# Sparse-attention softmax: mask and relative bias moved from PE accumulation to a Pool-built table, with masked logits and normalisation on DVE

A Trainium2 kernel in raw Bass, reviewed for correctness before it was run.

## The reference

~~~python
import math
import jax, jax.numpy as jnp
from jax import lax
import numpy as np
D_MODEL = 1024
BATCH = 1
SEQ = 512
DEPTH = 2
DEC_BATCH = 1
DEC_SEQ = 64
PAST_LEN = 256
CHUNK = 64
Q_BLOCK = 128
H_A = 8
HD_A = 64
W_A = H_A * HD_A
H_B = 8
HD_B = 64
W_B = H_B * HD_B
H_IDX = 8
D_IDX = 64
MAX_SELECT = 256
N_BUCKETS = 32
MAX_DISTANCE = 128
LN_EPS = 1e-5
ALPHA = (2 * DEPTH) ** 0.25
BETA = (8 * DEPTH) ** -0.25
SB_SCALE = HD_A ** -0.5
ATT_SCALE = HD_B ** -0.5
SPLIT_SIZES = (W_A, W_A, W_A, W_A, W_B, HD_B, HD_B, W_B, H_IDX * D_IDX, D_IDX, H_IDX, D_MODEL, D_MODEL)
D_IN = 4 * W_A + 2 * W_B + 2 * HD_B + H_IDX * D_IDX + D_IDX + H_IDX + 2 * D_MODEL
kernel_name = 'stickbreak_dsa_hybrid_stream_step'
def layer_norm(x, g, b):
    xf = x.astype(jnp.float32)
    mu = jnp.mean(xf, axis=-1, keepdims=True)
    var = jnp.mean(jnp.square(xf - mu), axis=-1, keepdims=True)
    return ((xf - mu) * lax.rsqrt(var + LN_EPS) * g + b).astype(x.dtype)
def t5_bucket(rel):
    half = N_BUCKETS // 2
    max_exact = half // 2
    n = jnp.abs(rel)
    n_f = jnp.maximum(n, 1).astype(jnp.float32)
    large = max_exact + (jnp.log(n_f / max_exact) / math.log(MAX_DISTANCE / max_exact)
                         * (half - max_exact)).astype(jnp.int32)
    large = jnp.minimum(large, half - 1)
    return jnp.where(rel > 0, half, 0) + jnp.where(n < max_exact, n, large)
def stick_breaking(q, k, v, q_pos, k_pos):
    z = jnp.einsum('bthd,bshd->bhts', q, k).astype(jnp.float32) * SB_SCALE
    before = k_pos[None, :] < q_pos[:, None]
    log_keep = jnp.where(before, jax.nn.log_sigmoid(-z), 0.0)
    later = lax.cumsum(log_keep, axis=3, reverse=True) - log_keep
    a = jnp.where(before, jnp.exp(jax.nn.log_sigmoid(z) + later), 0.0)
    return jnp.einsum('bhts,bshd->bthd', a.astype(v.dtype), v)
def sparse_attention(q, k, v, q_idx, w_idx, k_idx, q_pos, k_pos, rel_bias, n_select):
    admissible = (k_pos[None, :] // CHUNK) <= (q_pos[:, None] // CHUNK)
    head_scores = jax.nn.relu(jnp.einsum('bthi,bsi->bths', q_idx, k_idx).astype(jnp.float32))
    index_score = jnp.einsum('bth,bths->bts', w_idx.astype(jnp.float32), head_scores)
    index_score = jnp.where(admissible[None], index_score, -jnp.inf)
    _, sel = lax.top_k(index_score, n_select)
    sel_pos = k_pos[sel]
    valid = (sel_pos // CHUNK) <= (q_pos[None, :, None] // CHUNK)
    gather = jax.vmap(lambda rows, idx: rows[idx])
    k_sel = gather(k, sel)
    v_sel = gather(v, sel)
    logits = jnp.einsum('bthd,btkd->bhtk', q, k_sel).astype(jnp.float32) * ATT_SCALE
    bias = rel_bias[t5_bucket(sel_pos - q_pos[None, :, None])]
    logits = logits + jnp.moveaxis(bias, 3, 1).astype(jnp.float32)
    logits = jnp.where(valid[:, None], logits, -jnp.inf)
    p = jax.nn.softmax(logits, axis=-1)
    return jnp.einsum('bhtk,btkd->bthd', p.astype(v.dtype), v_sel)
def _to_blocks(a):
    b, t = a.shape[:2]
    return jnp.moveaxis(a.reshape(b, t // Q_BLOCK, Q_BLOCK, *a.shape[2:]), 1, 0)
def _from_blocks(a):
    a = jnp.moveaxis(a, 0, 1)
    return a.reshape(a.shape[0], a.shape[1] * a.shape[2], *a.shape[3:])
def _blockwise(fn, q_arrays, q_pos):
    xs = tuple(_to_blocks(a) for a in q_arrays) + (q_pos.reshape(-1, Q_BLOCK),)
    return _from_blocks(lax.map(lambda args: fn(*args), xs))
def _split_points():
    return [int(c) for c in np.cumsum(SPLIT_SIZES)[:-1]]
def trunk_layer(x, past, q_pos, k_pos, blocked, n_select, w_in, b_in, w_pa, w_pb, w_out, ln_g, ln_b, rel_bias):
    b, t, _ = x.shape
    proj = x @ w_in + b_in
    (q_a, k_a, v_a, g_a, q_b, k_b, v_b, g_b, q_i, k_i, w_i, r_a, r_b) = jnp.split(proj, _split_points(), axis=-1)
    q_a = q_a.reshape(b, t, H_A, HD_A)
    k_a = k_a.reshape(b, t, H_A, HD_A)
    v_a = v_a.reshape(b, t, H_A, HD_A)
    q_b = q_b.reshape(b, t, H_B, HD_B)
    q_i = q_i.reshape(b, t, H_IDX, D_IDX)
    new_rows = (k_a, v_a, k_b, v_b, k_i)
    if past is not None:
        k_a, v_a, k_b, v_b, k_i = (jnp.concatenate([p, n], axis=1) for p, n in zip(past, new_rows))
    if blocked:
        y_a = _blockwise(lambda qa, qp: stick_breaking(qa, k_a, v_a, qp, k_pos), (q_a,), q_pos)
        y_b = _blockwise(lambda qb, qi, wi, qp: sparse_attention(qb, k_b, v_b, qi, wi, k_i, qp, k_pos, rel_bias, n_select),
                         (q_b, q_i, w_i), q_pos)
    else:
        y_a = stick_breaking(q_a, k_a, v_a, q_pos, k_pos)
        y_b = sparse_attention(q_b, k_b, v_b, q_i, w_i, k_i, q_pos, k_pos, rel_bias, n_select)
    y_a = y_a.reshape(b, t, W_A) * jax.nn.silu(g_a)
    y_b = y_b.reshape(b, t, W_B) * jax.nn.silu(g_b)
    merged = jax.nn.sigmoid(r_a) * (y_a @ w_pa) + jax.nn.sigmoid(r_b) * (y_b @ w_pb)
    x = layer_norm(ALPHA * x + merged @ w_out, ln_g, ln_b)
    return x, new_rows
def setup_inputs(seed: int = 0) -> dict:
    key = jax.random.key(seed)
    ks = jax.random.split(key, 18)
    nrm = jax.random.normal
    f32 = jnp.float32
    col_scale = jnp.concatenate([jnp.full((n,), s, f32) for n, s in zip(
        SPLIT_SIZES, (1.0, 1.0, BETA, 1.0, 1.0, 1.0, BETA, 1.0, 1.0, 1.0, 1.0, 1.0, 1.0))])
    return {
        'x_prompt': nrm(ks[0], (BATCH, SEQ, D_MODEL), f32),
        'x_sample': nrm(ks[1], (DEC_BATCH, DEC_SEQ, D_MODEL), f32),
        'cache_sb_k': nrm(ks[2], (DEPTH, DEC_BATCH, PAST_LEN, H_A, HD_A), f32),
        'cache_sb_v': BETA * nrm(ks[3], (DEPTH, DEC_BATCH, PAST_LEN, H_A, HD_A), f32),
        'cache_dsa_k': nrm(ks[4], (DEPTH, DEC_BATCH, PAST_LEN, HD_B), f32),
        'cache_dsa_v': BETA * nrm(ks[5], (DEPTH, DEC_BATCH, PAST_LEN, HD_B), f32),
        'cache_idx_k': nrm(ks[6], (DEPTH, DEC_BATCH, PAST_LEN, D_IDX), f32),
        'ln_in_g': 1.0 + 0.02 * nrm(ks[7], (D_MODEL,), f32),
        'ln_in_b': 0.02 * nrm(ks[8], (D_MODEL,), f32),
        'w_in': nrm(ks[9], (DEPTH, D_MODEL, D_IN), f32) * (D_MODEL ** -0.5) * col_scale,
        'b_in': 0.02 * nrm(ks[10], (DEPTH, D_IN), f32),
        'w_proj_a': nrm(ks[11], (DEPTH, W_A, D_MODEL), f32) * (W_A ** -0.5),
        'w_proj_b': nrm(ks[12], (DEPTH, W_B, D_MODEL), f32) * (W_B ** -0.5),
        'w_out': nrm(ks[13], (DEPTH, D_MODEL, D_MODEL), f32) * (D_MODEL ** -0.5) * BETA,
        'ln_g': 1.0 + 0.02 * nrm(ks[14], (DEPTH, D_MODEL), f32),
        'ln_b': 0.02 * nrm(ks[15], (DEPTH, D_MODEL), f32),
        'rel_bias': 0.2 * nrm(ks[16], (N_BUCKETS, H_B), f32),
    }
def reference(x_prompt, x_sample, cache_sb_k, cache_sb_v, cache_dsa_k, cache_dsa_v, cache_idx_k,
              ln_in_g, ln_in_b, w_in, b_in, w_proj_a, w_proj_b, w_out, ln_g, ln_b, rel_bias):
    seq = x_prompt.shape[1]
    dec_seq = x_sample.shape[1]
    past_len = cache_sb_k.shape[2]
    pos_prompt = jnp.arange(seq, dtype=jnp.int32)
    pos_keys_s = jnp.arange(past_len + dec_seq, dtype=jnp.int32)
    pos_query_s = pos_keys_s[past_len:]
    n_sel_prompt = min(MAX_SELECT, seq // 4)
    n_sel_sample = min(MAX_SELECT, (past_len + dec_seq) // 4)
    hp = layer_norm(x_prompt, ln_in_g, ln_in_b)
    hs = layer_norm(x_sample, ln_in_g, ln_in_b)
    rows_p, rows_s = [], []
    for layer in range(DEPTH):
        weights = (w_in[layer], b_in[layer], w_proj_a[layer], w_proj_b[layer], w_out[layer],
                   ln_g[layer], ln_b[layer], rel_bias)
        hp, new_p = trunk_layer(hp, None, pos_prompt, pos_prompt, True, n_sel_prompt, *weights)
        past = (cache_sb_k[layer], cache_sb_v[layer], cache_dsa_k[layer], cache_dsa_v[layer], cache_idx_k[layer])
        hs, new_s = trunk_layer(hs, past, pos_query_s, pos_keys_s, False, n_sel_sample, *weights)
        rows_p.append(new_p)
        rows_s.append(new_s)
    new_sb_k_p, new_sb_v_p, new_dsa_k_p, new_dsa_v_p, new_idx_k_p = (jnp.stack(r) for r in zip(*rows_p))
    new_sb_k_s, new_sb_v_s, new_dsa_k_s, new_dsa_v_s, new_idx_k_s = (jnp.stack(r) for r in zip(*rows_s))
    return (hp, hs, new_sb_k_p, new_sb_v_p, new_dsa_k_p, new_dsa_v_p, new_idx_k_p,
            new_sb_k_s, new_sb_v_s, new_dsa_k_s, new_dsa_v_s, new_idx_k_s)
_drawn_inputs = setup_inputs
def setup_inputs(seed=0):
    import zlib
    import numpy as np
    out = dict(_drawn_inputs(seed))
    spreads = {}
    factors = {'cache_sb_k': 8.0,
     'cache_sb_v': 8.0,
     'cache_dsa_k': 5.506,
     'cache_dsa_v': 4.447,
     'cache_idx_k': 4.958,
     'ln_in_g': 2.79,
     'ln_in_b': 2.923,
     'w_proj_b': 3.886,
     'rel_bias': 8.0}
    for name, (base, spread) in spreads.items():
        noise = np.random.default_rng([zlib.crc32(name.encode()), seed]).standard_normal(out[name].shape)
        drawn = base * np.exp(spread * noise) if base else spread * noise
        out[name] = __import__('jax').numpy.asarray(drawn.astype(out[name].dtype))
    for name, factor in factors.items():
        out[name] = (out[name] * factor).astype(out[name].dtype)
    return out
~~~

## The kernel before

This version passed the check below.

Parts that the change does not touch are left out, as marked.

~~~python
import numpy as np
import concourse.bass as bass
from concourse import mybir
from contextlib import ExitStack
D = 1024
DEPTH = 2
SEQ = 512
DEC = 64
PAST = 256
TOK = DEC + SEQ
KEYS = PAST + TOK
NH = 8
HD = 64
W = NH * HD
D_IN = 4 * W + 2 * W + 2 * HD + W + HD + NH + 2 * D
CHUNK = 64
ALPHA = (2 * DEPTH) ** 0.25
LN_EPS = 1e-5
SCALE = HD ** -0.5
N_BUCKETS = 32
MAX_DISTANCE = 128
K8 = D // 128
HALF = TOK // 2
PAIRS = NH // 2
NEG = -1.0e30
TAKEN = -3.4e38
BARRED = -3.3e38
TAKEN_BELOW = -3.35e38
SP_CLAMP = 40.0
SEL_PROMPT = min(256, SEQ // 4)
SEL_SAMPLE = min(256, (PAST + DEC) // 4)
REL = 384
C_QA, C_KA, C_VA, C_GA = 0, W, 2 * W, 3 * W
C_QB = 4 * W
C_KB = C_QB + W
C_GB = C_KB + 2 * HD
C_QI = C_GB + W
C_KI = C_QI + W
C_RA = C_KI + HD + NH
C_RB = C_RA + D
UNITS = ([("KI", 0)] + [("QI", m) for m in range(4)] + [("KV", 0)]
# ... lines 42 to 44 left out
NU = len(UNITS)
U = {x: n for n, x in enumerate(UNITS)}
N_WO = U[("WO", 0)]
CHUNKS = ([("KI", 0, 1), ("QI", 0, 2), ("QI", 1, 2), ("KV", 0, 1)]
# ... lines 49 to 51 left out
NC = len(CHUNKS)
assert NC % 2 == 0 and NU % 2 == 0
FIRST_UNIT = [sum(c[2] for c in CHUNKS[:n]) for n in range(NC + 1)]
DMAS = [2 if c[0] == "PR" else 1 for c in CHUNKS]
SLOT_DMAS = [sum(DMAS[n] for n in range(s, NC, 2)) for s in range(2)]
CHUNK_OF = [n for n, c in enumerate(CHUNKS) for _ in range(c[2])]
def arrived_at(c):
    return sum(DMAS[n] for n in range(c % 2, c + 1, 2))
GROUP = []
for _k, _m in UNITS[:N_WO]:
    GROUP.append(GROUP[-1] + (2 if UNITS[len(GROUP) - 1][0] == "PR" else 1) if GROUP else 0)
NG = GROUP[-1] + 2
# ... lines 64 to 68 left out
BIAS_COL = {"QA": 0, "KA": 4, "VA": 8, "GA": 12, "QB": 16, "KV": 20, "GB": 21, "QI": 25, "KI": 29, "RA": 30, "RB": 38}
NBIAS = 46
TILES = [(0, DEC)] + [(DEC + 128 * i, 128) for i in range(4)]
PROMPT_I = [3, 2, 1]
IDX = [("p", i) for i in PROMPT_I] + [("s", 0)]
N_IDX = len(IDX)
BT_ORDER = IDX + [("p", 0)]
N_B = len(BT_ORDER) * NH
def tile_of(kind, i):
    if kind == "s":
        return 0, 0, DEC, 0, PAST + DEC, 0, 0
    at = sum(128 * (j + 1) for j in range(i))
    return i + 1, DEC + 128 * i, 128, PAST + DEC, 128 * (i + 1), 320 + at - 128, 320 + at
N_SC = 320 + 256 + 384 + 512
N_MASK = 320 + 128 + 256 + 384 + 512
TR = [("KV", 0)] + [("KA", m) for m in range(4)] + [("VA", m) for m in range(4)]
TR_AFTER = {U[x] + 1: j for j, x in enumerate(TR)}
N_TR = len(TR)
A_BLOCKS = [3, 2, 1, 0]
SP_AT = {3: 0, 2: 256, 1: 768, 0: 1536}
def build(nc, A, outs):
    f32, f32r, bf16 = mybir.dt.float32, mybir.dt.float32r, mybir.dt.bfloat16
    ALU, ACT, AX = mybir.AluOpType, mybir.ActivationFunctionType, mybir.AxisListType
    (y_prompt, y_sample, sbk_p, sbv_p, dk_p, dv_p, ik_p, sbk_s, sbv_s, dk_s, dv_s, ik_s) = outs
    scratch = nc.dram_tensor("rel_bias_rows", [128, NH, REL], f32, kind="Internal").ap()
    ctx = ExitStack()
    with ctx:
        def sb(name, shape, dt):
            return ctx.enter_context(nc.sbuf_tensor(name, shape, dt))
        def sem(name):
            return ctx.enter_context(nc.semaphore(name))
# ... lines 100 to 104 left out
        w_lo = [sb(f"w_lo{s}", [128, 1024], f32r) for s in range(2)]
        qy = sb("qy", [128, 8, TOK], f32)
        bias_near = sb("bias_near", [128, NH, 256], f32)
        mask = sb("mask", [128, N_MASK], bf16)
        const = sb("const", [128, 5, 128], f32)
        ident_b = sb("ident_b", [128, 128], bf16)
        causal_b = sb("causal_b", [128, 128], bf16)
        bias_all = sb("bias_all", [128, DEPTH * NBIAS], f32)
        bias = sb("bias", [128, NBIAS], f32)
        bias_q = sb("bias_q", [128, 8], f32)
        ki_nat = sb("ki_nat", [128, 5, HD + NH], f32)
        kv_nat = sb("kv_nat", [128, 7, 128], f32)
        stage = sb("stage", [128, 2, 640], f32)
        top8 = sb("top8", [128, 2, 8], f32)
        neg_max = sb("neg_max", [128, 4], f32)
        row_sum = sb("row_sum", [128, 4], f32)
        row_inv = sb("row_inv", [128, 4], f32)
        stats = sb("stats", [128, 5, 24], f32)
        mean_var = sb("mean_var", [128, 5, 2], f32)
        std = sb("std", [128, 5], f32)
        rstd = sb("rstd", [128, 5], f32)
        shift = sb("shift", [128, 5], f32)
        one_eps = sb("one_eps", [128, 2], f32)
        REGION = 2 * 8 * TOK * 2
        with nc.sbuf_tensor("attn", [128, REGION], f32) as attn:
            pass
        late_y_hi = sb("late_y_hi", [128, 8, TOK], f32r)
        late_y_lo = sb("late_y_lo", [128, 8, TOK], f32r)
        late_m_hi = sb("late_m_hi", [128, 8, TOK], f32r)
        late_m_lo = sb("late_m_lo", [128, 8, TOK], f32r)
        def view(at, *shape):
            n = int(np.prod(shape))
            assert at + n <= REGION, (at, n)
# ... lines 138 to 144 left out
        o_v = o_kt + PAIRS * KEYS
        o_x = o_v + 7 * W
        q_diag = view(o_qd, PAIRS, 2, TOK)
        past_a = view(o_qd, 2, W)
        past_b = view(o_qd + 2 * W, 2, 128)
        past_i = view(o_qd + 2 * W + 256, 2, 128)
        kT_a = view(o_kt, PAIRS, KEYS)
        v_a = view(o_v, 7, W)
        relu = view(o_v, 3, 512)
        kb2 = view(o_x, 2, KEYS)
        ki2 = view(o_x + 2 * KEYS, 2, KEYS)
        score = view(o_x + 4 * KEYS, N_SC)
        tmp_T = view(o_x + 4 * KEYS + N_SC, 2, TOK)
        prob = view(o_x + 2 * KEYS, 4, 512)
        prob_T = view(o_x + 2 * KEYS + 2048, 4, 512)
        e_buf = view(o_x, 2, 2, 512)
        sp_buf = view(o_x + 2048, 2560)
        a_buf = view(o_x + 2048 + 2560, 2, 2, 512)
        sp_sample = stage[:, 0, 0:384]
        rows = view(0, NH, REL)
        rel_in = view(NH * REL, NH)
        onehot = view(NH * REL + 64, REL)
        rel_wide = view(NH * REL + 64 + REL, NH, 128)
        bias_rows = view(NH * REL + 64 + REL + NH * 128, 128)
        ident, neg_tri, neg_one, causal_f, admit_f = (const[:, n, :] for n in range(5))
        gb = qy[:, 0:4, :].rearrange("p m t -> p (m t)")[:, 0:2 * D].rearrange("p (a n) -> p a n", a=2)
        ps = ctx.enter_context(nc.psum_tensor("ps", [128, 8, 512], f32))
        s_const = sem("const_arrived")
        s_const_b = sem("const_cast")
        s_rel = sem("rel_arrived")
        s_relw = sem("rel_widened")
# ... lines 176 to 196 left out
        s_zero = sem("zeros_written")
        s_grp = sem("dense_group_done")
        s_ev = sem("dense_evacuated")
        s_pr = sem("merged_ready")
        s_dup = sem("keys_duplicated")
        s_kin = sem("ki_transposed")
        s_kinev = sem("ki_nat_ready")
        s_is = sem("index_scores_done")
        s_relu = sem("relu_ready")
        s_acc = sem("score_accumulated")
        s_top = sem("top_step")
        s_mask = sem("mask_ready")
        s_tr = sem("token_major_in_psum")
        s_trev = sem("token_major_ready")
        s_lg = sem("logits_done")
        s_mx = sem("row_max_ready")
        s_ex = sem("exp_done")
        s_ri = sem("row_inv_ready")
        s_pn = sem("prob_ready")
        s_pt = sem("prob_transposed")
        s_ptev = sem("prob_T_ready")
        s_pv = sem("yb_done")
        s_yb = sem("yb_evacuated")
        s_z = sem("z_done")
        s_min = sem("z_clamped")
        s_e = sem("exp_z_ready")
        s_ln = sem("log_ready")
        s_sp = sem("softplus_ready")
        s_lw = sem("log_weights_done")
        s_aw = sem("weights_ready")
        s_av = sem("ya_done")
# ... lines 228 to 245 left out
        s_out = sem("outputs_stored")
        s_passed_sp, s_passed_pe, s_passed_dve, s_passed_pool = (sem(f"waits_passed_{e}")
                                                                 for e in ("sp", "pe", "dve", "pool"))
        s_kv_st = sem("kv_stored")
# ... lines 250 to 296 left out
        def _(sp):
# ... lines 298 to 314 left out
            sp.dma_start(bias_near[:, :, :],
                         bass.AP(scratch.tensor, 127, [[NH * REL - 1, 128], [REL, NH], [1, 256]])).then_inc(s_bn, 16)
            with sp.Fori(0, DEPTH) as L:
                for c in range(NC):
# ... lines 319 to 322 left out
        def _(pe):
# ... lines 324 to 331 left out
            nb = DEPTH * NBIAS
            nc.tensor.transpose(ps[:, 0, 0:nb], bias_rows[0:nb, :], ident[0:nb, 0:nb]).then_inc(s_biasT, 1)
            with pe.Fori(0, DEPTH) as L:
                def wait_evacuated(g):
# ... lines 336 to 404 left out
                for ti, (kind, i) in enumerate(IDX):
                    tt, t0, n, k0, nk, _, _ = tile_of(kind, i)
                    for h in range(NH):
                        s = NH * ti + h
                        if s >= 4:
                            pe.wait_ge(s_relu, L * NH * N_IDX + s - 3)
                        mm(ps[0:n, 4 + s % 4, 0:nk], qy[:, h // 2, t0:t0 + n], ki2[:, h % 2, k0:k0 + nk],
                           start=True, stop=True).then_inc(s_is, 1)
                pe.wait_ge(s_relu, L * NH * N_IDX + NH * N_IDX)
                def to_token_major(j):
                    kind, m = TR[j]
# ... lines 416 to 424 left out
                    last.then_inc(s_tr, 1)
                for u in range(5, U[("GA", 0)]):
                    dense(u)
                    if u in TR_AFTER:
                        to_token_major(TR_AFTER[u])
                to_token_major(N_TR - 1)
                pe.wait_ge(s_trev, L * N_TR + N_TR)
                pe.wait_ge(s_ev, L * (N_WO - 8) + U[("GA", 0)])
                pe.wait_ge(s_bn, 16)
                pe.wait_ge(s_dup, L * 64 + 64)
                pe.wait_ge(s_zero, L * 6 + 6)
                def logits(s):
                    ti, h = divmod(s, NH)
                    kind, i = BT_ORDER[ti]
                    tt, t0, n, k0, nk, _, mk = tile_of(kind, i)
                    if h == 0:
                        pe.wait_ge(s_mask, L * N_IDX + min(ti + 1, N_IDX))
                    if s >= 4:
                        pe.wait_ge(s_ex, L * N_B + s - 3)
                    out = ps[0:n, s % 4, :]
                    mm(out[:, 0:nk], qy[:, 4 + h // 2, t0:t0 + n], kb2[:, h % 2, k0:k0 + nk], start=True, stop=False)
                    mm(out[:, 0:nk], ident_b[0:n, 0:n], mask[0:n, mk:mk + nk], start=False, stop=True)
                    if kind == "s":
                        near, bn = (PAST - 128, nk), bias_near[0:n, h, 0:128 + DEC]
                    elif i == 0:
                        near, bn = (0, nk), bias_near[:, h, 128:256]
                    else:
                        near, bn = (nk - 256, nk), bias_near[:, h, :]
                    mm(out[:, near[0]:near[1]], ident[0:n, 0:n], bn, start=False, stop=True,
                       skip_group_check=True).then_inc(s_lg, 1)
                def transpose_probs(s):
                    ti, h = divmod(s, NH)
                    _, _, n, _, nk, _, _ = tile_of(*BT_ORDER[ti])
                    wait_apart(pe, s_passed_pe, s_pn, L * N_B + s + 1)
                    if s >= 2:
                        wait_apart(pe, s_passed_pe, s_ptev, L * N_B + s - 1)
                    for b in range((nk + 127) // 128):
                        kn = min(128, nk - 128 * b)
                        last = nc.tensor.transpose(ps[0:kn, 4 + s % 2, n * b:n * b + n],
                                                   prob[0:n, s % 4, 128 * b:128 * b + kn], ident[0:n, 0:n])
                    last.then_inc(s_pt, 1)
                def weigh_values(p):
                    ti, m = divmod(p, PAIRS)
                    kind, i = BT_ORDER[ti]
                    _, _, n, _, nk, _, _ = tile_of(kind, i)
                    pe.wait_ge(s_ptev, L * N_B + 2 * p + 2)
                    if p >= 2:
                        pe.wait_ge(s_yb, L * (N_B // 2) + p - 1)
                    nb = (nk + 127) // 128
                    for b in range(nb):
# ... lines 475 to 481 left out
                for s in range(N_B + 6):
# ... lines 483 to 486 left out
                    if s >= 6 and s % 2 == 0:
                        weigh_values((s - 6) // 2)
                pe.wait_ge(s_yb, L * (N_B // 2) + N_B // 2)
                def stick_z(q):
                    m, r = divmod(q, 5)
# ... lines 492 to 589 left out
        def _(act):
# ... lines 591 to 607 left out
            with act.Fori(0, DEPTH) as L:
# ... lines 609 to 620 left out
                def evacuate(u):
# ... lines 622 to 626 left out
                    src = ps[0:rows_in, 2 * (g % 2):2 * (g % 2) + 2, 0:HALF]
                    def put(dst, func=ACT.Identity, b=None, scale=1.0, s=src):
                        return act_f(dst.rearrange("p (a n) -> p a n", a=2), s, func,
                                     bias=bias[0:rows_in, col:col + 1] if b is None else b, scale=scale)
# ... lines 631 to 671 left out
                for t, (t0, n) in enumerate(TILES):
                    for kk in range(2):
                        i = 2 * t + kk
                        act.wait_ge(s_xt, L * 10 + i + 1)
                        act_f(xT_hi[:, 4 * kk:4 * kk + 4, t0:t0 + n],
                              ps[:, 4 + i % 4, 0:4 * n].rearrange("p (k n) -> p k n", k=4), ACT.Copy).then_inc(s_xhi, 1)
                act_f(bias[:, :], bias_all[:, bass.ds(L * NBIAS, NBIAS)], ACT.Copy).then_inc(s_biasq, 1)
                act.wait_ge(s_biasq, L * 3 + 1)
                act_f(bias_q[:, 0:4], bias[:, 0:4], ACT.Copy, scale=SCALE).then_inc(s_biasq, 1)
                act_f(bias_q[:, 4:8], bias[:, 16:20], ACT.Copy, scale=SCALE).then_inc(s_biasq, 1)
                act.wait_ge(s_biasq, L * 3 + 3)
                evacuate(0)
# ... lines 684 to 686 left out
                act.wait_ge(s_kin, L + 1)
                act_f(ki_nat[:, :, :], ps[:, 4, 0:360].rearrange("p (t c) -> p t c", t=5), ACT.Copy).then_inc(s_kinev, 1)
                for u in range(2, 5):
                    evacuate(u)
# ... lines 691 to 694 left out
                    for bank, dst in ((4, ki2), (5, kb2)):
                        for hh in range(2):
                            p = slice(64 * hh, 64 * hh + 64)
                            act_f(dst[p, hh, 0:PAST], ps[p, bank, 0:PAST], ACT.Copy).then_inc(s_pastev, 1)
                    act_f(kT_a[:, :, 0:PAST], ps[:, 6:8, :].rearrange("p a (b n) -> p (a b) n", b=2),
                          ACT.Copy).then_inc(s_pastev, 1)
                for ti, (kind, i) in enumerate(IDX):
                    _, _, n, _, nk, _, _ = tile_of(kind, i)
                    for h in range(NH):
                        s = NH * ti + h
                        act.wait_ge(s_is, L * NH * N_IDX + s + 1)
                        if s >= 3:
                            act.wait_ge(s_acc, L * NH * N_IDX + s - 2)
                        act_f(relu[0:n, s % 3, 0:nk], ps[0:n, 4 + s % 4, 0:nk], ACT.Relu).then_inc(s_relu, 1)
                def token_major(j):
                    kind, m = TR[j]
# ... lines 711 to 718 left out
                    else:
                        if m == 0:
                            act.wait_ge(s_acc, L * NH * N_IDX + NH * N_IDX)
                        dst = v_a[:, 0:5, 128 * m:128 * m + 128]
                    act_f(dst, src, ACT.Copy).then_inc(s_trev, 1)
                for u in range(5, U[("GA", 0)]):
                    evacuate(u)
                    head(u + 2)
                    if u in TR_AFTER:
                        token_major(TR_AFTER[u])
                token_major(N_TR - 1)
                def exp_row(s):
                    ti, h = divmod(s, NH)
                    _, _, n, _, nk, _, _ = tile_of(*BT_ORDER[ti])
                    act.wait_ge(s_mx, L * N_B + s + 1)
                    if s >= 4:
                        act.wait_ge(s_pt, L * N_B + s - 3)
                        act.wait_ge(s_ri, L * N_B + s - 3)
                    act_f(prob[0:n, s % 4, 0:nk], ps[0:n, s % 4, 0:nk], ACT.Exp, bias=neg_max[0:n, s % 4:s % 4 + 1],
                          accum_out=row_sum[0:n, s % 4:s % 4 + 1]).then_inc(s_ex, 1)
                def move_probs(s):
                    ti, h = divmod(s, NH)
                    _, _, n, _, nk, _, _ = tile_of(*BT_ORDER[ti])
                    act.wait_ge(s_pt, L * N_B + s + 1)
                    if s >= 4:
                        act.wait_ge(s_pv, L * (N_B // 2) + (s - 4) // 2 + 1)
                    full = nk // 128
                    last = act_f(prob_T[:, s % 4, 0:n * full], ps[:, 4 + s % 2, 0:n * full], ACT.Copy)
                    if nk % 128:
                        last = act_f(prob_T[0:nk % 128, s % 4, n * full:n * full + n],
                                     ps[0:nk % 128, 4 + s % 2, n * full:n * full + n], ACT.Copy)
                    last.then_inc(s_ptev, 1)
                act.preload_act_table_set("natural_log_exp_and_others")
                act.wait_ge(s_mask, L * N_IDX + N_IDX)
                for s in range(N_B + 3):
                    if s < N_B:
# ... lines 755 to 761 left out
                def log_term(q):
# ... lines 763 to 768 left out
                    for i, v in enumerate(views):
                        at = L * 6 * PAIRS + 6 * m + r + i + 1
                        act.wait_ge(s_min, at)
                        act_f(v, v, ACT.Exp).then_inc(s_e, 1)
                        act.wait_ge(s_e, at)
                        act_f(v, v, ACT.Ln, bias=one_eps[0:v.shape[0], 0:1]).then_inc(s_ln, 1)
                def weights(q):
                    m, r = divmod(q, 5)
# ... lines 777 to 798 left out
                for u in range(U[("RA", 0)], N_WO):
# ... lines 800 to 803 left out
                    if kind == "PR":
                        act.wait_ge(s_pr, L * 8 + m + 1)
                        act_f(late_m_hi[:, m, :], qy[:, sig_slot("RA", m), :], ACT.Copy).then_inc(s_mhi, 1)
                for u in range(N_WO, NU - 2):
                    head(u + 2)
                norm_steps((L + 1) * 5)
        @block.vector
        def _(dve):
# ... lines 812 to 816 left out
            dve.wait_ge(s_const, 16)
            v.tensor_copy(ident_b[:, :], ident).then_inc(s_const_b, 1)
            v.tensor_copy(causal_b[:, :], causal_f).then_inc(s_const_b, 1)
            v.tensor_copy(mask[:, 320:448], admit_f).then_inc(s_const_b, 1)
            dve.wait_ge(s_const_b, 6)
            dve.wait_ge(s_rel, 32)
            for h in range(NH):
                v.tensor_scalar(rel_wide[0:N_BUCKETS, h, :], neg_one[0:N_BUCKETS, :], -1.0,
                                rel_in[0:N_BUCKETS, h:h + 1], ALU.mult, ALU.mult).then_inc(s_relw, 1)
            def norm_stats(t, n):
                v.bn_stats(stats[:, t, 6 * n:6 * n + 6], x_nat[:, t, 256 * n:256 * n + 256]).then_inc(s_bnst, 1)
            def layer_norm(done):
                for t in range(7):
                    if t < 5:
                        wait_apart(dve, s_passed_dve, s_bnst, 4 * done + 16 + t)
                        v.bn_aggr(mean_var[:, t, :], stats[:, t, :]).then_inc(s_mv, 1)
                    if 1 <= t < 6:
                        k = t - 1
                        dve.wait_ge(s_std, done + k + 1)
                        v.reciprocal(rstd[:, k:k + 1], std[:, k:k + 1]).then_inc(s_rstd, 1)
                        dve.wait_ge(s_rstd, done + k + 1)
                        v.tensor_scalar(shift[:, k:k + 1], mean_var[:, k, 0:1], rstd[:, k:k + 1], -1.0,
                                        ALU.mult, ALU.mult).then_inc(s_shift, 1)
                    if t >= 2:
                        k = t - 2
                        dve.wait_ge(s_norm, done + k + 1)
                        v.tensor_tensor(x_nat[:, k, :], x_nat[:, k, :], gb[:, 0, :], ALU.mult).then_inc(s_scaled, 1)
                        dve.wait_ge(s_scaled, done + k + 1)
                        v.tensor_tensor(x_nat[:, k, 0:512], x_nat[:, k, 0:512], gb[:, 1, 0:512],
                                        ALU.add).then_inc(s_x0, 1)
            dve.wait_ge(s_xin, 32)
            dve.wait_ge(s_gb_in, 32)
# ... lines 849 to 852 left out
            with dve.Fori(0, DEPTH) as L:
# ... lines 854 to 869 left out
                N_TOP = 2 * (3 * (SEL_PROMPT // 8) + SEL_SAMPLE // 8) + 3
                def accumulate(ti):
                    kind, i = IDX[ti]
                    tt, _, n, _, nk, sc, _ = tile_of(kind, i)
                    acc = score[0:n, sc:sc + nk]
                    for h in range(NH):
                        s = NH * ti + h
                        dve.wait_ge(s_relu, L * NH * N_IDX + s + 1)
                        w = ki_nat[0:n, tt, HD + h:HD + h + 1]
                        if h == 0:
                            v.tensor_scalar(acc, relu[0:n, s % 3, 0:nk], w, None, ALU.mult).then_inc(s_acc, 1)
                        else:
                            dve.wait_ge(s_acc, L * NH * N_IDX + s)
                            v.scalar_tensor_tensor(acc, relu[0:n, s % 3, 0:nk], w, acc, ALU.mult,
                                                   ALU.add).then_inc(s_acc, 1)
                for ti in range(N_IDX):
                    accumulate(ti)
                dve.wait_ge(s_acc, L * NH * N_IDX + NH * N_IDX)
                for ti, (kind, i) in enumerate(IDX):
                    tt, _, n, _, nk, sc, mk = tile_of(kind, i)
                    acc = score[0:n, sc:sc + nk]
                    if kind == "p":
                        v.memset(score[0:CHUNK, sc + nk - CHUNK:sc + nk], BARRED).then_inc(s_top, 1)
                        n_top += 1
                        wait_apart(dve, s_passed_dve, s_top, L * N_TOP + n_top)
                    for r in range((SEL_PROMPT if kind == "p" else SEL_SAMPLE) // 8):
                        v.max(top8[0:n, r % 2, :], acc).then_inc(s_top, 1)
                        n_top += 1
                        wait_apart(dve, s_passed_dve, s_top, L * N_TOP + n_top)
                        v.match_replace(acc, top8[0:n, r % 2, :], acc, TAKEN).then_inc(s_top, 1)
                        n_top += 1
                        wait_apart(dve, s_passed_dve, s_top, L * N_TOP + n_top)
                    v.tensor_scalar(mask[0:n, mk:mk + nk], acc, TAKEN_BELOW, NEG, ALU.is_gt,
                                    ALU.mult).then_inc(s_mask, 1)
                assert n_top == N_TOP
                def row_max(s):
                    ti, h = divmod(s, NH)
                    _, _, n, _, nk, _, _ = tile_of(*BT_ORDER[ti])
                    dve.wait_ge(s_lg, L * N_B + s + 1)
                    v.tensor_reduce(neg_max[0:n, s % 4:s % 4 + 1], ps[0:n, s % 4, 0:nk], AX.X, ALU.max,
                                    negate=True).then_inc(s_mx, 1)
                def inverse(s):
                    ti, h = divmod(s, NH)
                    _, _, n, _, nk, _, _ = tile_of(*BT_ORDER[ti])
                    dve.wait_ge(s_ex, L * N_B + s + 1)
                    if s >= 4:
                        dve.wait_ge(s_pn, L * N_B + s - 3)
                    v.reciprocal(row_inv[0:n, s % 4:s % 4 + 1], row_sum[0:n, s % 4:s % 4 + 1]).then_inc(s_ri, 1)
                def yb_out(p):
                    ti, m = divmod(p, PAIRS)
                    _, t0, n, _, _, _, _ = tile_of(*BT_ORDER[ti])
                    dve.wait_ge(s_pv, L * (N_B // 2) + p + 1)
                    v.tensor_copy(qy[:, m, t0:t0 + n], ps[:, 6 + p % 2, 0:n]).then_inc(s_yb, 1)
                for s in range(N_B + 7):
                    if s < N_B:
                        row_max(s)
                    if 1 <= s < N_B + 1:
                        inverse(s - 1)
                    if s >= 7 and s % 2 == 1:
                        yb_out((s - 7) // 2)
                nq = 5 * PAIRS
                def z_views(q):
                    r = q % 5
                    if r < 4:
                        i = A_BLOCKS[r]
                        n = SEQ - 128 * i
                        return [(ps[:, 2 * (q % 3):2 * (q % 3) + 2, 0:n], e_buf[:, q % 2, :, 0:n],
                                 sp_buf[:, SP_AT[i]:SP_AT[i] + 2 * n].rearrange("p (a n) -> p a n", a=2))]
                    return [(ps[0:p, 2 * (q % 3), a:b], e_buf[0:p, q % 2, 0, a:b], sp_sample[0:p, a:b])
                            for p, a, b in ((128, 0, 256), (DEC, 256, 384))]
                def clamp(q):
                    m, r = divmod(q, 5)
                    dve.wait_ge(s_z, L * nq + q + 1)
                    for z, e, _ in z_views(q):
                        v.tensor_scalar(e, z, SP_CLAMP, None, ALU.min).then_inc(s_min, 1)
                def softplus(q):
                    m, r = divmod(q, 5)
# ... lines 947 to 952 left out
                    for i, (z, e, sp_) in enumerate(z_views(q)):
                        dve.wait_ge(s_ln, L * 6 * PAIRS + 6 * m + r + i + 1)
                        v.tensor_tensor(sp_, z, e, ALU.max).then_inc(s_sp, 1)
                def ya_out(m, which):
                    dve.wait_ge(s_av, L * nq + 5 * m + (4 if which == 0 else 5))
                    if which == 0:
                        v.tensor_copy(qy[:, 4 + m, DEC:TOK], ps[:, 6, :]).then_inc(s_ya, 1)
                    else:
                        v.tensor_copy(qy[:, 4 + m, 0:DEC], ps[:, 7, 0:DEC]).then_inc(s_ya, 1)
                for q in range(nq + 4):
                    if 1 <= q < nq + 1:
# ... lines 964 to 973 left out
                for i in range(8):
                    u = U[("GA", 0)] + i
                    dve.wait_ge(s_ev, L * (N_WO - 8) + act_evacs(u) + 1)
                    y = qy[:, y_row(i), :]
                    v.tensor_tensor(y, y, stage[:, i % 2, 0:TOK], ALU.mult).then_inc(s_gate, 1)
                for m in range(8):
                    u = U[("PR", m)]
                    dve.wait_ge(s_ev, L * (N_WO - 8) + act_evacs(u))
                    for i, kind in enumerate(("RA", "RB")):
                        g = GROUP[u] + i
                        dve.wait_ge(s_grp, L * NG + g + 1)
                        sg = qy[:, sig_slot(kind, m), :].rearrange("p (a n) -> p a n", a=2)
                        v.tensor_tensor(sg, sg, ps[:, 2 * (g % 2):2 * (g % 2) + 2, 0:HALF], ALU.mult).then_inc(s_mul, 1)
                    dve.wait_ge(s_mul, L * 16 + 2 * m + 2)
                    a, b = qy[:, sig_slot("RA", m), :], qy[:, sig_slot("RB", m), :]
                    v.tensor_tensor(a, a, b, ALU.add).then_inc(s_pr, 1)
                for n in range(4):
                    for t, (t0, nt) in enumerate(TILES):
                        dve.wait_ge(s_wo, L * 40 + 10 * n + 5 + t + 2)
                        xs = x_nat[0:nt, t, 256 * n:256 * n + 256]
                        v.scalar_tensor_tensor(xs, xs, ALPHA, ps[0:nt, (5 * n + t) % 8, 0:256], ALU.mult,
                                               ALU.add).then_inc(s_res, 1)
                        if t >= 1:
                            dve.wait_ge(s_res, L * 20 + 5 * n + t)
# ... lines 998 to 1003 left out
        def _(pool):
            g = nc.gpsimd
            for t in range(5):
                pool.wait_ge(s_scaled, t + 1)
                g.tensor_tensor(x_nat[:, t, 512:D], x_nat[:, t, 512:D], gb[:, 1, 512:D], ALU.add).then_inc(s_x, 1)
            pool.sem_inc(s_lo, 1)
            with pool.Fori(0, DEPTH) as L:
                def rest(u):
                    pool.wait_ge(s_hi, L * NU + u + 1)
                    src, hi, lo = unit_views(u)
                    g.tensor_tensor(lo, src, hi.bitcast(f32), ALU.subtract).then_inc(s_lo, 1)
                rest(0)
                rest(1)
                pool.wait_ge(s_reld, 16)
                pool.wait_ge(s_biasT, 1)
                pool.wait_ge(s_wo, L * 40 + 1)
                LS = bass.ds(L, 1)
                for dst, src in ((past_i, A["cache_idx_k"]), (past_b, A["cache_dsa_k"])):
# ... lines 1022 to 1030 left out
                def duplicate(unit, slot, dst):
                    wait_apart(pool, s_passed_pool, s_ev, L * (N_WO - 8) + act_evacs(unit) + 1)
                    for hh in range(2):
                        g.dma_start(dst[64 * hh:64 * hh + 64, hh, PAST:KEYS], tmp_T[0:64, slot, :]).then_inc(s_dup, 16)
                duplicate(U[("KI", 0)], 0, ki2)
                rest(2)
                rest(3)
                wait_apart(pool, s_passed_pool, s_kinev, L + 1)
                g.dma_start(ik_s[LS, 0].rearrange("o t d -> (o t) d"), ki_nat[0:DEC, 0, 0:HD]).then_inc(s_ki_st, 16)
                g.dma_start(ik_p[LS, 0].rearrange("o (t p) d -> p (o t) d", p=128), ki_nat[:, 1:5, 0:HD]).then_inc(s_ki_st, 16)
                def store(j):
                    wait_apart(pool, s_passed_pool, s_trev, L * N_TR + j + 1)
                    kind, m = TR[j]
                    if kind == "KV":
# ... lines 1045 to 1051 left out
                        g.dma_start(sbk_s[LS, 0, :, 2 * m:2 * m + 2].rearrange("o t h d -> (o t) (h d)"),
                                    s[0:DEC, 0, :]).then_inc(s_ka_st[m % 2], 16)
                        g.dma_start(sbk_p[LS, 0, :, 2 * m:2 * m + 2].rearrange("o (t p) h d -> p (o t) (h d)", p=128),
                                    s[:, 1:5, :]).then_inc(s_ka_st[m % 2], 16)
                    elif m == 3:
                        g.dma_start(sbv_s[LS, 0].rearrange("o t h d -> (o t) (h d)"), v_a[0:DEC, 0, :]).then_inc(s_va_st, 16)
                        g.dma_start(sbv_p[LS, 0].rearrange("o (t p) h d -> p (o t) (h d)", p=128),
                                    v_a[:, 1:5, :]).then_inc(s_va_st, 16)
                for u in range(4, U[("GA", 0)] + 2):
                    rest(u)
                    if u == U[("KV", 0)] + 1:
                        duplicate(U[("KV", 0)], 1, kb2)
                    if u - 2 in TR_AFTER:
                        store(TR_AFTER[u - 2])
                store(N_TR - 1)
                for s in range(N_B):
                    ti, h = divmod(s, NH)
                    _, _, n, _, nk, _, _ = tile_of(*BT_ORDER[ti])
                    wait_apart(pool, s_passed_pool, s_ri, L * N_B + s + 1)
                    p = prob[0:n, s % 4, 0:nk]
                    g.tensor_scalar(p, p, row_inv[0:n, s % 4:s % 4 + 1], 1.0, ALU.mult, ALU.mult).then_inc(s_pn, 1)
                for i in range(8):
                    rest(U[("GA", 0)] + 2 + i)
                    pool.wait_ge(s_yhi, L * 8 + i + 1)
                    g.tensor_tensor(late_y_lo[:, i, :], qy[:, y_row(i), :], late_y_hi[:, i, :].bitcast(f32),
                                    ALU.subtract).then_inc(s_ylo, 1)
                for u in range(U[("RA", 0)], N_WO):
                    kind, m = UNITS[u]
                    if kind == "PR":
                        pool.wait_ge(s_mhi, L * 8 + m + 1)
                        g.tensor_tensor(late_m_lo[:, m, :], qy[:, sig_slot("RA", m), :],
                                        late_m_hi[:, m, :].bitcast(f32), ALU.subtract).then_inc(s_mlo, 1)
                    rest(u + 2)
                wait_apart(pool, s_passed_pool, s_mlo, L * 8 + 8)
                g.dma_start(gb[:, 0, :], A["ln_g"][LS, :].rearrange("o n -> (o n)").partition_broadcast(128)).then_inc(s_gb, 16)
                g.dma_start(gb[:, 1, :], A["ln_b"][LS, :].rearrange("o n -> (o n)").partition_broadcast(128)).then_inc(s_gb, 16)
                for u in range(N_WO + 2, NU):
                    rest(u)
                for t in range(5):
                    pool.wait_ge(s_scaled, (L + 1) * 5 + t + 1)
                    g.tensor_tensor(x_nat[:, t, 512:D], x_nat[:, t, 512:D], gb[:, 1, 512:D], ALU.add).then_inc(s_x, 1)
            pool.wait_ge(s_x0, (DEPTH + 1) * 5)
            pool.wait_ge(s_x, (DEPTH + 1) * 5)
            g.dma_start(y_sample[0], x_nat[0:DEC, 0, :]).then_inc(s_out, 16)
            g.dma_start(y_prompt[0].rearrange("(t p) d -> p t d", p=128), x_nat[:, 1:5, :]).then_inc(s_out, 16)
            pool.wait_ge(s_out, 32)
            pool.wait_ge(s_ki_st, DEPTH * 32)
            pool.wait_ge(s_kv_st, DEPTH * 64)
            for s in range(2):
                pool.wait_ge(s_ka_st[s], DEPTH * 64)
            pool.wait_ge(s_va_st, DEPTH * 32)
def constants():
    c = np.zeros((128, 5, 128), np.float32)
# ... lines 1105 to 1119 left out
INS = ["x_prompt", "x_sample", "cache_sb_k", "cache_sb_v", "cache_dsa_k", "cache_dsa_v", "cache_idx_k",
       "ln_in_g", "ln_in_b", "w_in", "b_in", "w_proj_a", "w_proj_b", "w_out", "ln_g", "ln_b", "rel_bias"]
OUTS = [(1, SEQ, D), (1, DEC, D),
        (DEPTH, 1, SEQ, NH, HD), (DEPTH, 1, SEQ, NH, HD), (DEPTH, 1, SEQ, HD), (DEPTH, 1, SEQ, HD), (DEPTH, 1, SEQ, HD),
        (DEPTH, 1, DEC, NH, HD), (DEPTH, 1, DEC, NH, HD), (DEPTH, 1, DEC, HD), (DEPTH, 1, DEC, HD), (DEPTH, 1, DEC, HD)]
def kernel(**inputs):
# ... lines 1126 to 1130 left out
    for name, a in given.items():
        arrays[f"in_{name}"] = a
        A[name] = nc.dram_tensor(f"in_{name}", a.shape, mybir.dt.from_np(a.dtype), kind="ExternalInput").ap()
    outs = [nc.dram_tensor(f"out_{i}", s, mybir.dt.float32, kind="ExternalOutput").ap() for i, s in enumerate(OUTS)]
# ... lines 1135 to 1138 left out
~~~

## The change

The change takes the mask and bias matmuls out of the logits step, so PE only computes q·k. Pool prepares a two-slot `mask_bias` table of selection mask plus near relative bias. DVE adds it to the PSUM logits, writes the sum to `prob` and takes the row maximum in one `tensor_tensor_reduce`. ACT then exponentiates `prob` in place, and DVE does the normalisation that Pool used to do.

~~~diff
--- before.py
+++ after.py
@@ -116,8 +116,9 @@
         kv_nat = sb("kv_nat", [128, 7, 128], f32)
         stage = sb("stage", [128, 2, 640], f32)
         top8 = sb("top8", [128, 2, 8], f32)
         neg_max = sb("neg_max", [128, 4], f32)
+        row_max = sb("row_max", [128, 4], f32)
         row_sum = sb("row_sum", [128, 4], f32)
         row_inv = sb("row_inv", [128, 4], f32)
         stats = sb("stats", [128, 5, 24], f32)
         mean_var = sb("mean_var", [128, 5, 2], f32)
@@ -156,8 +157,9 @@
         score = view(o_x + 4 * KEYS, N_SC)
         tmp_T = view(o_x + 4 * KEYS + N_SC, 2, TOK)
         prob = view(o_x + 2 * KEYS, 4, 512)
         prob_T = view(o_x + 2 * KEYS + 2048, 4, 512)
+        mask_bias = view(o_x + 2 * KEYS + 4096, 2, 512)
         e_buf = view(o_x, 2, 2, 512)
         sp_buf = view(o_x + 2048, 2560)
         a_buf = view(o_x + 2048 + 2560, 2, 2, 512)
         sp_sample = stage[:, 0, 0:384]
@@ -208,9 +210,11 @@
         s_mask = sem("mask_ready")
         s_tr = sem("token_major_in_psum")
         s_trev = sem("token_major_ready")
         s_lg = sem("logits_done")
-        s_mx = sem("row_max_ready")
+        s_mb = sem("mask_bias_ready")
+        s_rm = sem("row_max_ready")
+        s_mx = sem("neg_max_ready")
         s_ex = sem("exp_done")
         s_ri = sem("row_inv_ready")
         s_pn = sem("prob_ready")
         s_pt = sem("prob_transposed")
@@ -436,23 +440,12 @@
                 def logits(s):
                     ti, h = divmod(s, NH)
                     kind, i = BT_ORDER[ti]
                     tt, t0, n, k0, nk, _, mk = tile_of(kind, i)
-                    if h == 0:
-                        pe.wait_ge(s_mask, L * N_IDX + min(ti + 1, N_IDX))
                     if s >= 4:
-                        pe.wait_ge(s_ex, L * N_B + s - 3)
-                    out = ps[0:n, s % 4, :]
-                    mm(out[:, 0:nk], qy[:, 4 + h // 2, t0:t0 + n], kb2[:, h % 2, k0:k0 + nk], start=True, stop=False)
-                    mm(out[:, 0:nk], ident_b[0:n, 0:n], mask[0:n, mk:mk + nk], start=False, stop=True)
-                    if kind == "s":
-                        near, bn = (PAST - 128, nk), bias_near[0:n, h, 0:128 + DEC]
-                    elif i == 0:
-                        near, bn = (0, nk), bias_near[:, h, 128:256]
-                    else:
-                        near, bn = (nk - 256, nk), bias_near[:, h, :]
-                    mm(out[:, near[0]:near[1]], ident[0:n, 0:n], bn, start=False, stop=True,
-                       skip_group_check=True).then_inc(s_lg, 1)
+                        pe.wait_ge(s_mx, L * N_B + s - 3)
+                    mm(ps[0:n, s % 4, 0:nk], qy[:, 4 + h // 2, t0:t0 + n], kb2[:, h % 2, k0:k0 + nk],
+                       start=True, stop=True).then_inc(s_lg, 1)
                 def transpose_probs(s):
                     ti, h = divmod(s, NH)
                     _, _, n, _, nk, _, _ = tile_of(*BT_ORDER[ti])
                     wait_apart(pe, s_passed_pe, s_pn, L * N_B + s + 1)
@@ -731,11 +724,10 @@
                     ti, h = divmod(s, NH)
                     _, _, n, _, nk, _, _ = tile_of(*BT_ORDER[ti])
                     act.wait_ge(s_mx, L * N_B + s + 1)
                     if s >= 4:
-                        act.wait_ge(s_pt, L * N_B + s - 3)
                         act.wait_ge(s_ri, L * N_B + s - 3)
-                    act_f(prob[0:n, s % 4, 0:nk], ps[0:n, s % 4, 0:nk], ACT.Exp, bias=neg_max[0:n, s % 4:s % 4 + 1],
+                    act_f(prob[0:n, s % 4, 0:nk], prob[0:n, s % 4, 0:nk], ACT.Exp, bias=neg_max[0:n, s % 4:s % 4 + 1],
                           accum_out=row_sum[0:n, s % 4:s % 4 + 1]).then_inc(s_ex, 1)
                 def move_probs(s):
                     ti, h = divmod(s, NH)
                     _, _, n, _, nk, _, _ = tile_of(*BT_ORDER[ti])
@@ -901,31 +893,43 @@
                         wait_apart(dve, s_passed_dve, s_top, L * N_TOP + n_top)
                     v.tensor_scalar(mask[0:n, mk:mk + nk], acc, TAKEN_BELOW, NEG, ALU.is_gt,
                                     ALU.mult).then_inc(s_mask, 1)
                 assert n_top == N_TOP
-                def row_max(s):
+                def masked_logits(s):
                     ti, h = divmod(s, NH)
                     _, _, n, _, nk, _, _ = tile_of(*BT_ORDER[ti])
                     dve.wait_ge(s_lg, L * N_B + s + 1)
-                    v.tensor_reduce(neg_max[0:n, s % 4:s % 4 + 1], ps[0:n, s % 4, 0:nk], AX.X, ALU.max,
-                                    negate=True).then_inc(s_mx, 1)
-                def inverse(s):
+                    if s >= 4:
+                        dve.wait_ge(s_pt, L * N_B + s - 3)
+                    wait_apart(dve, s_passed_dve, s_mb, L * N_B + s + 1)
+                    v.tensor_tensor_reduce(out=prob[0:n, s % 4, 0:nk], in0=ps[0:n, s % 4, 0:nk],
+                                           in1=mask_bias[0:n, s % 2, 0:nk], scale=1.0, scalar=TAKEN,
+                                           op0=ALU.add, op1=ALU.max,
+                                           accum_out=row_max[0:n, s % 4:s % 4 + 1]).then_inc(s_rm, 1)
+                    dve.wait_ge(s_rm, L * N_B + s + 1)
+                    v.tensor_scalar(neg_max[0:n, s % 4:s % 4 + 1], row_max[0:n, s % 4:s % 4 + 1], -1.0, None,
+                                    ALU.mult).then_inc(s_mx, 1)
+                def normalise(s):
                     ti, h = divmod(s, NH)
                     _, _, n, _, nk, _, _ = tile_of(*BT_ORDER[ti])
+                    inv = row_inv[0:n, s % 4:s % 4 + 1]
                     dve.wait_ge(s_ex, L * N_B + s + 1)
                     if s >= 4:
                         dve.wait_ge(s_pn, L * N_B + s - 3)
-                    v.reciprocal(row_inv[0:n, s % 4:s % 4 + 1], row_sum[0:n, s % 4:s % 4 + 1]).then_inc(s_ri, 1)
+                    v.reciprocal(inv, row_sum[0:n, s % 4:s % 4 + 1]).then_inc(s_ri, 1)
+                    dve.wait_ge(s_ri, L * N_B + s + 1)
+                    p = prob[0:n, s % 4, 0:nk]
+                    v.tensor_scalar(p, p, inv, None, ALU.mult).then_inc(s_pn, 1)
                 def yb_out(p):
                     ti, m = divmod(p, PAIRS)
                     _, t0, n, _, _, _, _ = tile_of(*BT_ORDER[ti])
                     dve.wait_ge(s_pv, L * (N_B // 2) + p + 1)
                     v.tensor_copy(qy[:, m, t0:t0 + n], ps[:, 6 + p % 2, 0:n]).then_inc(s_yb, 1)
                 for s in range(N_B + 7):
                     if s < N_B:
-                        row_max(s)
+                        masked_logits(s)
                     if 1 <= s < N_B + 1:
-                        inverse(s - 1)
+                        normalise(s - 1)
                     if s >= 7 and s % 2 == 1:
                         yb_out((s - 7) // 2)
                 nq = 5 * PAIRS
                 def z_views(q):
@@ -1063,14 +1067,22 @@
                         duplicate(U[("KV", 0)], 1, kb2)
                     if u - 2 in TR_AFTER:
                         store(TR_AFTER[u - 2])
                 store(N_TR - 1)
+                pool.wait_ge(s_bn, 16)
                 for s in range(N_B):
                     ti, h = divmod(s, NH)
-                    _, _, n, _, nk, _, _ = tile_of(*BT_ORDER[ti])
-                    wait_apart(pool, s_passed_pool, s_ri, L * N_B + s + 1)
-                    p = prob[0:n, s % 4, 0:nk]
-                    g.tensor_scalar(p, p, row_inv[0:n, s % 4:s % 4 + 1], 1.0, ALU.mult, ALU.mult).then_inc(s_pn, 1)
+                    kind, i = BT_ORDER[ti]
+                    _, _, n, _, nk, _, mk = tile_of(kind, i)
+                    wait_apart(pool, s_passed_pool, s_mask, L * N_IDX + min(ti + 1, N_IDX))
+                    if s >= 2:
+                        wait_apart(pool, s_passed_pool, s_rm, L * N_B + s - 1)
+                    far, bn = {"s": (PAST - 128, bias_near[0:n, h, 0:128 + DEC])}.get(
+                        kind, (nk - 256, bias_near[:, h, :]) if i else (0, bias_near[:, h, 128:256]))
+                    mb = mask_bias[0:n, s % 2, :]
+                    if h < 2 and far:
+                        g.tensor_copy(mb[:, 0:far], mask[0:n, mk:mk + far])
+                    g.tensor_tensor(mb[:, far:nk], mask[0:n, mk + far:mk + nk], bn, ALU.add).then_inc(s_mb, 1)
                 for i in range(8):
                     rest(U[("GA", 0)] + 2 + i)
                     pool.wait_ge(s_yhi, L * 8 + i + 1)
                     g.tensor_tensor(late_y_lo[:, i, :], qy[:, y_row(i), :], late_y_hi[:, i, :].bitcast(f32),
~~~

## The check

The check is the build for the chip, then a run in the instruction-level simulator with its race detector on. The run must end, and the outputs must be finite and agree with the reference within bounds. The ways it can end:

A. it passes
B. a data race: two accesses to the same memory (SBUF, PSUM or DRAM) that nothing orders, a PSUM bank conflict among them
C. a semaphore race: a wait that different increments can meet, or an increment or clear that is not ordered with a wait and can change what the wait sees
D. deadlock or hang: instructions wait on each other for ever, whether the build finds the cycle, the simulator stops, or the run times out
E. NaN or inf turns up in an output or on the way
F. wrong values: finite, but they differ from the reference by more than the check allows
G. a read of memory that was never written or still holds another tile's data, or an access out of bounds
H. the build refuses the kernel: no space, an operand or instruction that the hardware rules do not allow, or a check of the builder such as low-precision accumulation
I. the chip stops the program with an error

## The review, before the run

**Space.** With `KEYS` = 832, `prob` covers o_x+1664..3712, `prob_T` 3712..5760 and `mask_bias` 5760..6784. If `o_qd` is 0 (its line is not shown), o_x is 11520. The end is then 18304, inside `REGION` = 18432. `row_max` adds 16 bytes per partition.

**Overlap with `tmp_T` (least trusted).** `tmp_T` is o_x+4800..5952, so `mask_bias` slot 0 covers its slot 1, columns 384..575.
- Pool's first write comes after `store(N_TR - 1)`, which waits for the last `s_trev`. That closes the PE transposes and the ACT evacuations.
- The KV `duplicate` DMA also reads slot 1. Only PE visibly waits on `s_dup` (`L * 64 + 64`), and Pool does not.
- If the VA units pass through `tmp_T`, their evacuation into slot 1 must already wait for that DMA, and `s_trev` then carries the order to Pool. Two `TOK`-wide slots fit this, but the evacuation code is not shown.
- - If VA goes elsewhere, this may be an unordered DMA read against a Pool write.

**Other overlaps.**
- `prob` covers `ki2`, whose PE reads end before the last `s_acc`.
- `prob` slot 3 covers the sample scores and part of p1. DVE writes it at s=3, after `normalise(0)` waited `s_ex`. ACT issued that exp behind `s_mask` at `L * N_IDX + N_IDX`.
- `a_buf` and `late_m_lo` reuse the `mask_bias` space only after the last `s_mx`.

**`mask_bias`.** DVE waits `s_mb` ≥ s+1. Pool waits `s_rm` ≥ s−1, so the reader of the same slot at s−2 has finished. The far copy runs only for h<2. Since `NH` is 8, s%2 equals h%2, so both slots are refilled for each tile and later heads rewrite only the near part. Widths:

| tile | copied | added |
|---|---|---|
| p3 | 256 | 256 |
| p2 | 128 | 256 |
| p1 | 0 | 256 |
| sample | 128 | 192 |
| p0 | 0 | 128 |

Every read column is written. The copy has no increment, but the add behind it on the same engine does. ACT already relies on this pattern for `prob_T`.

**`prob`.** DVE waits `s_pt` ≥ s−3 before overwriting the slot transposed at s−4. Exp waits `s_mx`, issued after `s_rm`. Normalise waits `s_ex` and `s_ri`, and PE waits `s_pn`. Dropping ACT's own `s_pt` wait is covered through `s_mx`.

**Small vectors.** `neg_max` is rewritten after the exp of s−4, because `normalise(s-4)` waited on it. `row_sum` is guarded by `s_ri`, and `row_inv` by `s_pn` ≥ s−3.

**PSUM.** Logits reuse bank s%4 after `s_mx` ≥ s−3, which follows DVE's read. PE may now start logits 0..3 during the top-k, but banks 0–3 were freed by the `s_ev` wait. The fused op has one PSUM input, so it respects the Trainium skill's PSUM page, which allows VectorE at most one tensor input from PSUM.

**Counts and cycles.** `s_mb`, `s_rm`, `s_mx`, `s_ri` and `s_pn` each rise 40 times a layer from one producer, and waits use `L * N_B`. `masked_logits(s)` needs the transpose of s−4. That transpose needs `normalise(s-4)`, done at DVE trip s−3, and an earlier `move_probs`. The old exp had the same lag of four. With PE lagging its transposes by three trips, no cycle appears. Besides `s_bn` and `s_rm` ≥ s−1, Pool needs only masks that DVE finishes before this loop.

**Mask reads.** Pool waits min(ti+1, 4). Tile columns are disjoint, p0's columns are constant, and the next layer's mask writes follow the last `s_mb`.

**Numerics.** The mask is 0 or −1e30, the near bias is added once, and the maximum starts from a finite −3.4e38. The Trainium skill's DVE page gives fp32 internal compute, so the sum matches the old accumulation within rounding. Masked entries still exponentiate to zero.

**Builder.** `tensor_tensor_reduce` is new here and mixes a PSUM input with an accumulator output. Pool's add mixes bf16 and fp32. Both look acceptable but have no precedent in the shown code.

Chances: A 68%, B 14%, C 2%, D 4%, E 1%, F 4%, G 1%, H 5%, I 1%.

Forecast: A

## The result

The version passed the check.

## Which parts matter

Each of these was run through the same check:

- the change without its part at lines 440 to 737 (from `if h == 0:`) of the kernel before: passed the check

## Why

**`prob` slots.** DVE now writes the slot first, ACT exponentiates it in place, DVE scales it and PE transposes it. Before the rewrite, DVE waits `dve.wait_ge(s_pt, L * N_B + s - 3)`, so the transpose of s−4 is done. ACT waits `s_mx`, which DVE issues after that wait and after `s_rm`. This is why ACT could lose its own `s_pt` wait: the order still reaches it through DVE. This wait keeps the sum for s off probabilities that PE has not yet transposed.

**`mask_bias` slots.** Pool fills slot s%2 after `s_rm` reaches `L * N_B + s - 1`, so DVE has finished with s−2, the last reader of that slot. DVE waits `s_mb` at s+1. A threshold one lower would let Pool overwrite a slot still being read. A threshold of s+1 would make Pool wait for a result that itself waits for Pool's `s_mb`.

**The far columns.** `if h < 2 and far:` copies the mask into both slots, because `NH` is 8 and s%2 equals h%2. Heads 2 to 7 rewrite only the near part, whose width is fixed within a tile. With `h == 0` instead, slot 1 would get no far mask: for p3 and p2 it would keep whatever the memory held before, and for the sample p1's mask plus bias.

**PSUM banks.** DVE is now the only reader of the logits, so `pe.wait_ge(s_mx, L * N_B + s - 3)` suffices to reuse bank s%4. Had exp still read PSUM, this wait by itself would not have covered exp, because `s_mx` rises before exp runs.

**Layout overlaps.** `prob` slot 3 covers the sample's scores and 64 columns of p1's. DVE reaches it at s=3, after `normalise(0)` has waited for an exp that ACT issues behind all masks of the layer. `mask_bias` slot 0 covers columns 384 to 575 of `tmp_T` slot 1. Pool reaches its first write there only after `store(N_TR - 1)`, hence after the last `s_trev`.

**Numerics.** The mask is 0 or −1e30, the bias is added once, and the maximum starts from the finite `TAKEN`. Masked entries become zero after exp.

**The partial run.** Without the part at lines 440 to 737, PE still adds mask and bias into PSUM, keeps its `s_mask` and `s_ex` waits, and exp reads PSUM. DVE then adds `mask_bias` a second time, but only into `prob`, which exp overwrites, and into the row maximum. A softmax does not change when the subtracted constant changes, and the two constants differ only by about the size of a bias term. That explains why this mixed version also passes. Its `mask_bias` values enter only as a shift, so it tests the schedule of the new Pool and DVE code, with PE's and ACT's old waits still in place, rather than the sum itself. The full run is the one that tests the sum as logits.

**Not settled.** Neither run says which wait orders the KV `duplicate` DMA, which reads `tmp_T` slot 1, before Pool's first `mask_bias` write. Pool shows no wait on `s_dup` there. The race detector raised nothing in either run, so an order exists or the detector does not see the pair. The likely chain runs through an evacuation that is not shown. The slips named above were not run.

## On a chip

The far `g.tensor_copy` carries no increment, so DVE relies on the completion of the `tensor_tensor` behind it. The Trainium skill's GPSIMD Engine Reference says an instruction completes when all eight cores' data has landed and that each core serves its own 16 partitions, but does not say outright that an earlier instruction's writes have landed too. How the chip computes the seeded maximum of `tensor_tensor_reduce` with one PSUM input rests on nothing shown.

## The review in hindsight

The forecast was right. The deciding steps were the walk over the `prob` slot, ending in "Dropping ACT's own `s_pt` wait is covered through `s_mx`", and the width table with "Since `NH` is 8, s%2 equals h%2". Together they closed ACT's removed wait and the partial refill, two of the places where this change takes something away.

The review put its least trust in the overlap of `mask_bias` with `tmp_T` and gave both possible outcomes. That was fair: the deciding evacuation code is not shown, and the pass does not identify the ordering line. The 14% on a data race matches that open point.

One small gap is real. Under PSUM it justifies the earlier release by "which follows DVE's read", but does not state that exp had been the second reader and no longer is. That is the fact that lets `s_mx` by itself replace `s_ex`. It can be read from the new `act_f(prob[0:n, s % 4, 0:nk], prob[0:n, s % 4, 0:nk], ...)`.

## What to carry to other kernels

When a buffer gets a new first writer, move the wait on its last reader to that writer, then check that every dropped wait is still reached through the chain. When a bank's release changes to an earlier semaphore, list all readers of the bank and confirm that none runs after it. A table refilled only in part needs its slot parity and its fixed and rewritten columns counted for every tile. A softmax test does not show that the row maximum is exact: the mixed version, with the bias counted twice in the maximum, passed.
